# A change to a kernel

A Trainium2 kernel in Tile. Each change is traced through the code before it is run; then its result is given, and at the end why.

## The inputs

From the reference program:

~~~python
D_MODEL = 1024
BATCH = 1
SEQ = 1024
DEPTH = 4
N_MIXERS = 4
EPS = 1e-6
CONV_WIDTH = 1024
CONV_K = 3
FOX_HEADS = 8
FOX_HEAD_DIM = 128
FOX_WIDTH = FOX_HEADS * FOX_HEAD_DIM
Q_BLOCK = 128
GDN_HEADS = 8
GDN_HEAD_DIM = 128
GDN_WIDTH = GDN_HEADS * GDN_HEAD_DIM
GDN_CONV_K = 4
GDN_CHUNK = 64
SWA_HEADS = 16
SWA_KV_HEADS = 4
SWA_GROUP = SWA_HEADS // SWA_KV_HEADS
SWA_HEAD_DIM = 64
SWA_WIDTH = SWA_HEADS * SWA_HEAD_DIM
SWA_KV_WIDTH = SWA_KV_HEADS * SWA_HEAD_DIM
WINDOW = 128
ROPE_THETA = 10000.0
N_CONV_LAYERS = (DEPTH + 3) // 4
N_FOX_LAYERS = (DEPTH + 2) // 4
N_GDN_LAYERS = (DEPTH + 1) // 4
N_SWA_LAYERS = DEPTH // 4
kernel_name = "hybrid_interleaved_mixers"
_drawn_inputs = setup_inputs
def setup_inputs(seed: int = 0) -> dict:
    key = jax.random.key(seed)
    ks = jax.random.split(key, 24)
    f32 = jnp.float32
    D = D_MODEL
    def lin(k, shape):
        return jax.random.normal(k, shape, f32) * (shape[-2] ** -0.5)
    x = jax.random.normal(ks[0], (BATCH, SEQ, D), f32)
    offset = jax.random.randint(ks[1], (BATCH, 1), 0, 1024, dtype=jnp.int32)
    positions = offset + jnp.arange(SEQ, dtype=jnp.int32)[None, :]
    norm_w = 1.0 + 0.1 * jax.random.normal(ks[2], (DEPTH, D), f32)
    final_norm_w = 1.0 + 0.1 * jax.random.normal(ks[3], (D,), f32)
    conv_w_in = lin(ks[4], (N_CONV_LAYERS, D, 4 * CONV_WIDTH))
    conv_w_conv = jax.random.normal(ks[5], (N_CONV_LAYERS, CONV_K, CONV_WIDTH), f32) * (CONV_K ** -0.5)
    conv_w_out = lin(ks[6], (N_CONV_LAYERS, CONV_WIDTH, D))
    fox_w_in = lin(ks[7], (N_FOX_LAYERS, D, 4 * FOX_WIDTH + FOX_HEADS))
    fox_b_f = jax.random.uniform(ks[8], (N_FOX_LAYERS, FOX_HEADS), f32, 1.0, 5.0)
    fox_w_out = lin(ks[9], (N_FOX_LAYERS, FOX_WIDTH, D))
    gdn_w_in = lin(ks[10], (N_GDN_LAYERS, D, 4 * GDN_WIDTH + 2 * GDN_HEADS))
    gdn_w_conv = jax.random.normal(ks[11], (N_GDN_LAYERS, GDN_CONV_K, 3 * GDN_WIDTH), f32) * (GDN_CONV_K ** -0.5)
    gdn_a_log = jnp.log(jax.random.uniform(ks[12], (N_GDN_LAYERS, GDN_HEADS), f32, 1.0, 16.0))
    dt = jnp.exp(jax.random.uniform(ks[13], (N_GDN_LAYERS, GDN_HEADS), f32, math.log(1e-3), math.log(1e-1)))
    gdn_dt_bias = dt + jnp.log(-jnp.expm1(-dt))
    gdn_norm_w = 1.0 + 0.1 * jax.random.normal(ks[14], (N_GDN_LAYERS, GDN_HEAD_DIM), f32)
    gdn_w_out = lin(ks[15], (N_GDN_LAYERS, GDN_WIDTH, D))
    swa_w_in = lin(ks[16], (N_SWA_LAYERS, D, 2 * SWA_WIDTH + 2 * SWA_KV_WIDTH))
    swa_sinks = 0.5 * jax.random.normal(ks[17], (N_SWA_LAYERS, SWA_HEADS), f32)
    swa_w_out = lin(ks[18], (N_SWA_LAYERS, SWA_WIDTH, D))
    return {"x": x, "positions": positions, "norm_w": norm_w, "final_norm_w": final_norm_w,
            "conv_w_in": conv_w_in, "conv_w_conv": conv_w_conv, "conv_w_out": conv_w_out,
            "fox_w_in": fox_w_in, "fox_b_f": fox_b_f, "fox_w_out": fox_w_out,
            "gdn_w_in": gdn_w_in, "gdn_w_conv": gdn_w_conv, "gdn_a_log": gdn_a_log, "gdn_dt_bias": gdn_dt_bias,
            "gdn_norm_w": gdn_norm_w, "gdn_w_out": gdn_w_out,
            "swa_w_in": swa_w_in, "swa_sinks": swa_sinks, "swa_w_out": swa_w_out}
def setup_inputs(seed=0):
    import zlib
    import numpy as np
    out = dict(_drawn_inputs(seed))
    spreads = {}
    factors = {'swa_sinks': 22.402}
    for name, (base, spread) in spreads.items():
        noise = np.random.default_rng([zlib.crc32(name.encode()), seed]).standard_normal(out[name].shape)
        drawn = base * np.exp(spread * noise) if base else spread * noise
        out[name] = __import__('jax').numpy.asarray(drawn.astype(out[name].dtype))
    for name, factor in factors.items():
        out[name] = (out[name] * factor).astype(out[name].dtype)
    return out
~~~

## The kernel

This version passes the check below. Parts that the changes do not touch are left out, as marked.

~~~python
import itertools
import math
from contextlib import ExitStack
import numpy as np
import concourse.bass as bass
import concourse.tile as tile
from concourse import bass_utils, mybir
from concourse.masks import make_identity
from concourse._compat import with_exitstack
F32 = mybir.dt.float32
F32R = mybir.dt.float32r
I32 = mybir.dt.int32
# ... lines 13 to 17 left out
P = 128
D = 1024
S = 1024
NC_ = D // P
NH = 2
HT = S // NH
# ... lines 24 to 27 left out
def finish(steps):
    while True:
# ... lines 30 to 33 left out
class Core:
    def __init__(self, ctx, tc, a):
# ... lines 36 to 40 left out
        self.wp = ec(tc.tile_pool(name="wp", bufs=1))
        self.wk = ec(tc.tile_pool(name="wk", bufs=1))
# ... lines 43 to 45 left out
        self.hhi = [[self.act.tile([P, HT], F32R, name=f"hhi{c}_{h}") for h in range(NH)] for c in range(NC_)]
        self.hlo = [[self.act.tile([P, HT], F32R, name=f"hlo{c}_{h}") for h in range(NH)] for c in range(NC_)]
        self.Y = [[self.act.tile([P, HT], F32, name=f"y{c}_{h}") for h in range(NH)] for c in range(NC_)]
        self.xd = [[self.dram.tile([P, HT], F32, name=f"xd{c}_{h}") for h in range(NH)] for c in range(NC_)]
# ... lines 50 to 59 left out
    def params(self):
        nc, a = self.nc, self.a
        rows = [("norm_w", 4 * NC_), ("conv_w_conv", 3 * NC_), ("gdn_norm_w", 1), ("final_norm_w", NC_)]
        nr = sum(r for _, r in rows)
        prow = self.tmp("hf", 2)[:nr, :P]
        self.pcol, at = {}, 0
# ... lines 66 to 70 left out
        taps = self.tmp("hf", 2)[:96, :P]
# ... lines 72 to 87 left out
    def psum(self, tag, bufs=None):
        n = {"pj": 3, "tr": 2}.get(tag, 1) if bufs is None else bufs
        return self.ps.tile([P, 512], F32, name="ps_" + tag, tag=tag, bufs=n)
    def load_w(self, src, cols=P, eng=None):
        return [self.load_wk(src[j * 512:(j + 1) * 512, :], cols, eng) for j in range(2)]
    def load_wk(self, src, cols, eng=None):
        return self.split_w(self.raw_wk(src, cols), cols, eng)
    def raw_wk(self, src, cols):
        raw = self.wp.tile([P, 4, P], F32, name="wraw", bufs=3)
        self.nc.sync.dma_start(out=raw[:, :, :cols], in_=src.rearrange("(c p) n -> p c n", p=P))
        return raw
    def split_w(self, raw, cols, eng=None):
        nc = self.nc
        hi = self.wp.tile([P, 4, P], F32R, name="whi", bufs=WB)
        lo = self.wp.tile([P, 4, P], F32R, name="wlo", bufs=WB)
        nc.scalar.copy(hi[:, :, :cols], raw[:, :, :cols])
        (eng or nc.gpsimd).tensor_tensor(lo[:, :, :cols], raw[:, :, :cols], hi[:, :, :cols].bitcast(F32), op=ALU.subtract)
        return hi, lo
    def proj(self, w, half, m=P):
        return finish(self.proj_steps(w, half, m))
    def proj_steps(self, w, half, m=P, ps=None, cs=range(NC_)):
        nc = self.nc
        ps = self.psum("pj") if ps is None else ps
        for c in cs:
            hi, lo = w[c // 4]
            hi, lo = hi[:, c % 4, :m], lo[:, c % 4, :m]
            xhi, xlo = self.hhi[c][half], self.hlo[c][half]
            nc.tensor.matmul(ps[:m, :], hi, xhi, start=(c == 0), stop=False)
            nc.tensor.matmul(ps[:m, :], hi, xlo, start=False, stop=False)
            nc.tensor.matmul(ps[:m, :], lo, xhi, start=False, stop=(c == NC_ - 1))
            yield 64
        return ps
    def tmp(self, name, bufs=1):
        return self.wk.tile([P, HT], F32, name=name, tag=name, bufs=bufs)
    def gate2(self, w, c, half):
        finish(self.gate2_steps(w, c, half))
    def gate2_steps(self, w, c, half):
        nc = self.nc
        ps = yield from self.proj_steps(w, half)
        y = self.Y[c][half]
        nc.scalar.activation(y, ps, AF.Tanh, scale=0.5)
        nc.vector.scalar_tensor_tensor(y, y, 1.0, ps, op0=ALU.add, op1=ALU.mult)
    def split_y(self, c, half):
        nc = self.nc
        y = self.Y[c][half]
        nc.scalar.copy(self.hhi[c][half], y)
        nc.vector.tensor_tensor(self.hlo[c][half], y, self.hhi[c][half].bitcast(F32), op=ALU.subtract)
    def rstd_from(self, ssq_ps, n):
        nc = self.nc
        ms = self.small.tile([P, 8], F32, name="ms")
        nc.vector.tensor_scalar(ms[:, :n], ssq_ps, 1.0 / D, EPS, op0=ALU.mult, op1=ALU.add)
        rs = self.small.tile([P, 8], F32, name="rs")
        nc.gpsimd.tensor_tensor(rs[:, :n], ms[:, :n], self.mhalf[:, :n], op=ALU.pow)
        return rs
    def rms_rows(self, rs):
        nc = self.nc
        dg = self.tmp("acc").rearrange("p (b k) -> p b k", k=P)
        nc.vector.tensor_tensor(
            dg, self.ident[:, :].unsqueeze(1).broadcast_to([P, 4, P]),
            rs[:, 0:4].unsqueeze(2).broadcast_to([P, 4, P]), op=ALU.mult)
        rb = self.psum("tr")
        nc.tensor.matmul(rb, self.ones, dg[:, :, :], start=True, stop=True)
        return rb
    def norm_half(self, layer, half, rs):
        nc = self.nc
        rb = self.rms_rows(rs)
        for c in range(NC_):
            hf = self.tmp("hf", 2)
            nc.vector.scalar_tensor_tensor(
                hf, self.Y[c][half], self.col("norm_w", layer * NC_ + c), rb, op0=ALU.mult, op1=ALU.mult)
            nc.scalar.copy(self.hhi[c][half], hf)
            eng = nc.gpsimd if c % 2 else nc.vector
            eng.tensor_tensor(self.hlo[c][half], hf, self.hhi[c][half].bitcast(F32), op=ALU.subtract)
    def start(self, layer, wsrc, st):
        nc = self.nc
        x = self.a["x"]
        E = mybir.EngineType
        scratch = itertools.cycle(("t", "cs", "sz"))
        xb, raws = [], []
        for b in range(8):
            xb.append(st.tile([P, D], F32, name="xb", bufs=8))
            n = 2 if b == 3 else 1
            for q in range(n):
                qs = slice(q * D // n, (q + 1) * D // n)
                nc.sync.dma_start(out=xb[b][:, qs], in_=x[0, b * P:(b + 1) * P, qs])
            if b == 3:
                prow = self.params()
            for i in {3: (0, 1, 2), 7: (3,)}.get(b, ()) if wsrc else ():
                raws.append(self.raw_wk(wsrc[i // 2][i % 2 * 512:(i % 2 + 1) * 512, :], P))
        self.pre = []
        ssqs, rss, pts = [], [], [{}, {}]
        def stats(half, b, qs, q):
            src = xb[half * 4 + b][:, qs]
            jk = st.tile([P, D], mybir.dt.bfloat16, name=f"jk{q}", bufs=1)[:, qs]
            ssq = ssqs[half][:, b, q:q + 1]
            if q:
                nc.vector.tensor_tensor_reduce(jk, src, src, 1.0, 0.0, ALU.mult, ALU.add, ssq)
            else:
# ... lines 186 to 197 left out
        with self.tc.manual_schedule(engines={E.PE, E.Activation, E.DVE}):
            for half in range(NH):
                ssqs.append(self.small.tile([P, 4, 2], F32, name="ssq"))
            for c, t in enumerate(("sc", "sc", "ov", "pj", "pj", "pj")):
# ... lines 202 to 217 left out
            for half in range(NH):
                lows = []
                for c in range(NC_ + 1):
                    if c < NC_:
                        hf = st.tile([P, HT], F32, name=next(scratch), bufs=2)
                        nc.vector.scalar_tensor_tensor(
                            hf, self.Y[c][half], self.col("norm_w", layer * NC_ + c), rb, op0=ALU.mult, op1=ALU.mult)
                        nc.scalar.copy(self.hhi[c][half], hf)
                        arrive(half, c + (2 if half else AHEAD))
                        lows.append((c, hf))
                    if c:
                        e, hf = lows.pop(0)
                        nc.vector.tensor_tensor(self.hlo[e][half], hf, self.hhi[e][half].bitcast(F32), op=ALU.subtract)
# ... lines 231 to 241 left out
    def residual(self, c):
        for half in range(NH):
            self.nc.sync.dma_start(out=self.xd[c][half], in_=self.Y[c][half])
    def out_half(self, half, wload, nxt, last):
        nc = self.nc
        acc = self.tmp("acc")
# ... lines 248 to 250 left out
        for fo in range(0 if half else 3):
            w = wload(fo)
            early.append((w, (yield from self.proj_steps(w, half, cs=range(NC_ - 1)))))
        if early:
            yield 0
        for fo in range(NC_):
            xr = self.tmp("xr", 2)
            nc.sync.dma_start(out=xr, in_=self.xd[fo][half])
            if early:
                w, ps = early.pop(0)
                ps = yield from self.proj_steps(w, half, ps=ps, cs=(NC_ - 1,))
            else:
                ps = yield from self.proj_steps(wload(fo), half)
            y = self.Y[fo][half]
            nc.vector.tensor_tensor(y, ps, xr, op=ALU.add)
            if not last:
                nc.sync.dma_start(out=self.xd[fo][half], in_=y)
            if fo == 0:
                nc.scalar.activation(acc, y, AF.Square)
            else:
                sq = self.tmp("hf", 2)
                nc.scalar.activation(sq, y, AF.Square)
                nc.vector.tensor_tensor(acc, acc, sq, op=ALU.add)
            if last:
                nc.scalar.mul(y, y, self.col("final_norm_w", fo))
            if last and fo == 4:
                for b in range(4):
                    ots[b] = self.fin.tile([P, D], F32, name="ot", bufs=8)
                    pt = self.out_rows(half, b, 0)
                    if b % 2:
# ... lines 281 to 293 stand in the diff
        pts = [self.out_rows(half, b, 1) for b in range(4)]
        for q in range(2):
            for b in range(4):
                t0 = half * HT + b * P
                r = rs[:, b:b + 1]
                o = ots[b][:, q * 512:(q + 1) * 512]
                src = pts[b] if q else o
                if b % 2:
                    nc.scalar.mul(o, src, r)
                else:
                    nc.vector.tensor_scalar(o, src, r, None, op0=ALU.mult)
                nc.sync.dma_start(out=out[0, t0:t0 + P, q * 512:(q + 1) * 512], in_=o)
    def out_rows(self, half, b, q):
        pt = self.psum("tr") if b % 2 else self.psum("sc", 2)
        for c in range(4):
            self.nc.tensor.transpose(pt[:, c * P:(c + 1) * P], self.Y[q * 4 + c][half][:, b * P:(b + 1) * P], self.ident)
        return pt
def layer_conv(k, out):
    nc = k.nc
    w_in = k.a["conv_w_in"][0]
    with k.tc.tile_pool(name="cv", bufs=2) as p:
        k.start(0, [w_in[:, j * 1024:j * 1024 + P] for j in (1, 2)], p)
        for f in range(NC_):
            names = ("c", "v", "b", "z")
            off = {"b": 0, "c": 1, "v": 2, "z": 3}
            w = {}
            for n in names:
                c0 = off[n] * 1024 + f * P
                w[n] = k.pre.pop(0) if k.pre else k.load_w(w_in[:, c0:c0 + P])
# ... lines 323 to 344 left out
            def one_z(h, t):
                ps = k.proj(w["z"], h)
                if f == NC_ - 1:
                    for c in range(f):
                        k.split_y(c, h)
# ... lines 350 to 368 left out
            else:
                for h in range(2):
                    one_b(h, t[h])
                    one_z(h, t[h])
                    k.split_y(f, h)
    yield
def layer_fox(k, out):
# ... lines 376 to 378 left out
    wload = lambda j, hd: k.load_w(w_in[:, j * 1024 + hd * P:j * 1024 + (hd + 1) * P])
    with k.tc.tile_pool(name="fx", bufs=1) as p:
        def keys(w, h):
            ps = yield from k.proj_steps(w, h)
            hi = p.tile([P, HT], F32R, name="khi", bufs=3)
            lo = p.tile([P, HT], F32R, name="klo", bufs=3)
            nc.scalar.copy(hi, ps)
            nc.vector.tensor_tensor(lo, ps, hi.bitcast(F32), op=ALU.subtract)
            return hi, lo
        def queries(w, h):
            ps = yield from k.proj_steps(w, h)
            hi = p.tile([P, HT], F32R, name="qhi", bufs=2)
            lo = p.tile([P, HT], F32R, name="qlo", bufs=2)
            nc.scalar.mul(hi, ps, -sc)
            nc.vector.scalar_tensor_tensor(lo, ps, -sc, hi.bitcast(F32), op0=ALU.mult, op1=ALU.subtract)
            return hi, lo
        def wvalues(hd):
            w = []
            c0 = 2048 + hd * P
            for j in range(4):
                rows = w_in[j * 256:(j + 1) * 256, :].rearrange("(c p) n -> p c n", p=P)
                if hd:
                    raw = k.wp.tile([P, 2, 256], F32, name="wraw", bufs=3)
                    hi = k.wp.tile([P, 2, 256], F32R, name="whi", bufs=WB)
# ... lines 403 to 411 left out
                nc.gpsimd.tensor_tensor(lo, raw, hi.bitcast(F32), op=ALU.subtract)
                w.append((hi, lo))
            return w
        def values(w, b, fl):
# ... lines 416 to 418 left out
            for c in range(NC_):
                xhi, xlo = k.hhi[c][b // 4][:, tok], k.hlo[c][b // 4][:, tok]
# ... lines 421 to 427 left out
            nc.vector.scalar_tensor_tensor(lo, ps[:, 0:256], 0.5, hi.bitcast(F32), op0=ALU.mult, op1=ALU.subtract)
# ... lines 429 to 431 left out
        wk_, wq = wload(1, 0), wload(0, 0)
        ks0 = [(yield from keys(wk_, 0))]
        qs0 = [(yield from queries(wq, 0))]
# ... lines 435 to 443 left out
        def gates():
# ... lines 445 to 448 left out
            nc.vector.scalar_tensor_tensor(fl, fl, 0.0, ab, op0=ALU.min, op1=ALU.subtract)
# ... lines 450 to 461 left out
        for hd in range(8):
            if hd == 0:
                ks, qs = ks0, qs0
                wv = wvalues(0)
                ks.append(finish(keys(wk_, 1)))
                qs.append(finish(queries(wq, 1)))
                vs = [values(wv, b, fl) for b in range(8)]
                gates()
            else:
                wk_, wq = wload(1, hd), wload(0, hd)
                ks = [finish(keys(wk_, h)) for h in range(NH)]
                qs = [finish(queries(wq, h)) for h in range(NH)]
# ... lines 474 to 481 left out
            wz = wload(3, hd)
            for h in range(NH):
                k.gate2(wz, hd, h)
                if hd == 7:
                    for c in range(7):
                        k.split_y(c, h)
            for j in range(4):
# ... lines 489 to 493 left out
                for kk in range(j + 1):
# ... lines 495 to 510 left out
                    nc.vector.tensor_tensor(lo[:, :at], pt[:, :at], hi[:, :at].bitcast(F32), op=ALU.subtract)
# ... lines 512 to 520 left out
                if hd == 7 and j % 2 == 1:
                    k.split_y(7, j // 2)
def fox_probs(k, p, i, qs, ks, c_b, c_m):
# ... lines 524 to 553 left out
    for t, (lg, w) in enumerate(out):
# ... lines 555 to 560 left out
    return [lg for lg, _ in out]
def rope_tables(k, p):
    nc = k.nc
    tabs = [[k.dram.tile([P, HT], F32, name=f"tab{j}_{h}") for h in range(NH)] for j in range(2)]
# ... lines 565 to 571 left out
    for h in range(NH):
# ... lines 573 to 592 left out
def layer_swa(k, out):
    nc = k.nc
    w_in = k.a["swa_w_in"][0]
    with k.tc.tile_pool(name="sw", bufs=1) as p:
        tab = [[p.tile([P, HT], F32, name=f"rt{j}_{h}") for h in range(NH)] for j in range(2)]
        for h in range(NH):
# ... lines 599 to 609 left out
        def rope(w, h, scale):
            ps = yield from k.proj_steps(w, h)
            a = p.tile([P, HT], F32, name="ra", bufs=2)
            if scale == 1.0:
                nc.scalar.copy(a, ps)
            else:
                nc.scalar.mul(a, ps, scale)
            b = p.tile([P, HT], F32, name="rb", bufs=1)
            for d0, s0 in ((0, 32), (32, 0), (64, 96), (96, 64)):
                nc.sync.dma_start(out=b[d0:d0 + 32, :], in_=a[s0:s0 + 32, :])
            nc.gpsimd.tensor_tensor(a, a, tab[0][h], op=ALU.mult)
            nc.vector.tensor_tensor(b, b, tab[1][h], op=ALU.mult)
            nc.vector.tensor_tensor(a, a, b, op=ALU.add)
            return a
        vv = [p.tile([P, 4, P], F32R, name=f"vv{b}") for b in range(8)]
        def values(half):
            for b in range(4 * half, 4 * half + 4):
                ps = k.psum("pj")[:, :256]
                tok = slice((b % 4) * P, (b % 4 + 1) * P)
                for c in range(NC_):
                    xhi, xlo = k.hhi[c][half][:, tok], k.hlo[c][half][:, tok]
                    hi, lo = wv[c // 2][0][:, c % 2, :], wv[c // 2][1][:, c % 2, :]
                    nc.tensor.matmul(ps, xhi, hi, start=(c == 0), stop=False)
                    nc.tensor.matmul(ps, xhi, lo, start=False, stop=False)
                    nc.tensor.matmul(ps, xlo, hi, start=False, stop=(c == NC_ - 1))
                pv4 = ps.rearrange("p (v d) -> p v d", d=64)
                nc.scalar.mul(vv[b][:, :, 0:64], pv4, 0.5)
                nc.vector.scalar_tensor_tensor(vv[b][:, :, 64:128], pv4, 0.5, vv[b][:, :, 0:64].bitcast(F32),
                                               op0=ALU.mult, op1=ALU.subtract)
        def keys(w, h):
            ka[h] = yield from rope(w, h, 1.0)
        def split_keys(m, h):
            a = ka[h]
            kh = [p.tile([P, HT], F32R, name=f"kh{v}_{h}") for v in range(2)]
            kl = p.tile([P, HT], F32R, name=f"kl_{h}")
            for u in range(2):
                src = slice(u * 64, u * 64 + 64)
                for o in range(2):
                    eng = nc.scalar.copy if o else nc.vector.tensor_copy
                    eng(kh[u][o * 64:o * 64 + 64, :], a[src, :])
                nc.vector.tensor_tensor(kl[src, :], a[src, :], kh[u][src, :].bitcast(F32), op=ALU.subtract)
            kk[m, h] = kh, kl
        def queries(w, g, h):
            odd = g // 2 % 2
            a = yield from rope(w, h, -0.125)
            pair = []
            for u in range(2):
                q = p.tile([P, HT], F32R, name="qst", bufs=4)
                src = slice(u * 64, u * 64 + 64)
                hs = slice(odd * 64, odd * 64 + 64)
                ls = slice(64 - odd * 64, 128 - odd * 64)
                nc.scalar.copy(q[hs, :], a[src, :])
                if u == odd:
                    hsrc = q[hs, :]
                else:
                    hr = p.tile([P, HT], F32R, name="hr", bufs=1)
                    nc.vector.tensor_copy(hr[src, :], a[src, :])
                    hsrc = hr[src, :]
                nc.vector.tensor_tensor(q[ls, :], a[src, :], hsrc.bitcast(F32), op=ALU.subtract)
                pair.append(q)
            qs[g, h] = pair
        wload = lambda c0: k.load_w(w_in[:, c0:c0 + P])
        ka, kk, qs, wz = {}, {}, {}, {}
        def window(g):
            n = g + 1
            yield from k.gate2_steps(wz[g], g, 1)
            if n == 8:
                return
            yield from queries(wq[n], n, 0)
            if n < 7:
                wq[n + 1] = wload((n + 1) * P)
            yield from queries(wq[n], n, 1)
            if n % 4 == 0:
                wk_ = wload(1024 + n // 4 * P)
                for h in range(NH):
                    yield from keys(wk_, h)
            wz[n] = wload(1536 + n * P)
            yield from k.gate2_steps(wz[n], n, 0)
        wk_ = wload(1024)
        wq = {0: wload(0)}
        for h in range(NH):
            yield from keys(wk_, h)
            split_keys(0, h)
            yield from queries(wq[0], 0, h)
        wv = []
        for j in range(4):
            raw = k.wp.tile([P, 2, 256], F32, name="wraw", bufs=3)
            nc.sync.dma_start(out=raw, in_=w_in[j * 256:(j + 1) * 256, 1280:1536].rearrange("(c p) n -> p c n", p=P))
            hi = k.wp.tile([P, 2, 256], F32R, name="whi", bufs=WB)
            lo = k.wp.tile([P, 2, 256], F32R, name="wlo", bufs=WB)
            nc.scalar.copy(hi, raw)
            nc.gpsimd.tensor_tensor(lo, raw, hi.bitcast(F32), op=ALU.subtract)
            wv.append((hi, lo))
        for h in range(NH):
            values(h)
        wz[0] = wload(1536)
        finish(k.gate2_steps(wz[0], 0, 0))
        wq[1] = wload(P)
        with k.tc.manual_schedule(engines={mybir.EngineType.PE}):
            blks = {}
            def stage(n):
                if n in blks and next(blks[n], None) == "end":
                    del blks[n]
            def slot(fill, units):
                bud[0] += units
                while bud[0] > 0:
                    if fill is out and held[0]:
                        bud[0] = 0
                        return
                    c = next(fill, None)
                    if not c:
                        held[0], bud[0] = c == 0, 0
                        return c is None
                    bud[0] -= c
            bud, held = [0], [False]
            for n in range(64 + 4):
                g, i = n // 8, n % 8
                if i == 0 and g < 8:
                    if n:
                        finish(fill)
                    fill, bud[0] = window(g), 0
                if n == 64:
                    for c in range(7):
                        k.split_y(c, 1)
                if n < 64:
                    blks[n] = swa_block(k, p, g, i, qs[g, i // 4], kk, vv, sk, band)
                for s in range(3):
                    stage(n - (0, 2, 3)[s])
                    if n == 31 and s == 0:
                        for h in range(NH):
                            split_keys(1, h)
                    if s == 2:
                        stage(n - 4)
                        if n == 63:
                            k.split_y(7, 0)
                            held[0] = False
                    if g < 7:
                        slot(fill, 2 * 64 if g == 3 else 4 * 64 // 3)
                    elif g == 7:
                        if n * 3 + s < 56 * 3 + 7:
                            k.split_y(n * 3 + s - 56 * 3, 0)
                        if slot(fill, 85):
                            fill = out
                    elif n < 66:
                        slot(out, 64)
        k.split_y(7, 1)
def swa_block(k, p, g, i, q, kk, vv, sk, band):
    nc = k.nc
    kv = g // 2
    hs = slice((kv % 2) * 64, (kv % 2) * 64 + 64)
    qsl = slice((i % 4) * P, (i % 4 + 1) * P)
    kbs = [i - 1, i] if i else [0]
    n = len(kbs) * P
    ps = k.psum("sc", 2).rearrange("p (u n) -> p u n", u=2)
    lg = p.tile([P, HT], F32, name="lg", bufs=3).rearrange("p (u n) -> p u n", u=2)
    st = k.small.tile([P, 4, 2], F32, name="st", bufs=6)
    runs = []
    for kb in kbs:
        if runs and runs[-1][0] == kb // 4:
            runs[-1][2] += P
        else:
            runs.append([kb // 4, (kb % 4) * P, P])
    for u in range(2):
        at = 0
        for h, k0, w in runs:
            kh, kl = kk[g // 4, h]
            nc.tensor.matmul(ps[:, u, at:at + w], q[u][:, qsl], kh[kv % 2][:, k0:k0 + w], start=True, stop=False)
            nc.tensor.matmul(ps[:, u, at:at + w], q[u][hs, qsl], kl[hs, k0:k0 + w], start=False, stop=True)
            at += w
    for u in range(2):
# ... lines 780 to 798 left out
    nc.vector.tensor_tensor(lo[:, :2 * n], pt[:, :2 * n], hi[:, :2 * n].bitcast(F32), op=ALU.subtract)
    yield
    ov = k.psum("ov")
    for j, kb in enumerate(kbs):
# ... lines 803 to 814 left out
class Gdn:
    def __init__(self, k, p):
# ... lines 817 to 819 left out
        dt = lambda nm: [[k.dram.tile([P, HT], F32, name=f"{nm}{hd}_{h}") for h in range(NH)] for hd in range(8)]
        self.kT_d, self.kd_d, self.E_d = dt("gkT"), dt("gkd"), dt("gE")
        self.LT_d = [[k.dram.tile([4 * 129, P], F32, name=f"gLT{hd}_{h}") for h in range(NH)] for hd in range(8)]
        self.T_d = [[k.dram.tile([P, 32 * 32], F32, name=f"gT{b}_{t}") for t in range(2)] for b in range(2)]
# ... lines 824 to 826 left out
    def gate_setup(self):
# ... lines 828 to 839 left out
        self.br_d = [[k.dram.tile([1, HT], F32, name=f"gbr{hd}_{h}") for h in range(NH)] for hd in range(8)]
# ... lines 841 to 843 left out
    def gates(self):
# ... lines 845 to 847 left out
        for h in range(NH):
            ps = yield from k.proj_steps(self.wg, h, 16)
# ... lines 850 to 856 left out
        tmp = p.tile([P, 8, 8, 8], F32, name="qT", bufs=2)
        x, e, wt, q, eg = (tmp[:, i] for i in range(5))
# ... lines 859 to 867 left out
        nc.vector.scalar_tensor_tensor(wt, wt, -1.0, e, op0=ALU.add, op1=ALU.subtract)
# ... lines 869 to 871 left out
        nc.vector.tensor_tensor(x, x, e, op=ALU.subtract)
# ... lines 873 to 878 left out
        G = tmp[:, 5]
# ... lines 880 to 883 left out
        nc.vector.tensor_tensor(flat(cols[:, 3]), ps[:, 64:128], flat(G), op=ALU.subtract)
# ... lines 885 to 887 left out
        for i, src in enumerate((G, eg)):
            nc.tensor.transpose(ps[0:64, 128 + i * P:128 + (i + 1) * P], flat(src), k.ident)
        for i, dst in enumerate((self.g_d, self.eg_d)):
# ... lines 891 to 900 left out
    def conv_steps(self, w, grp, h, name, bufs, cut=False):
        k, p, nc = self.k, self.p, self.nc
        ps = yield from k.proj_steps(w, h)
# ... lines 904 to 914 left out
        for j, eng in ((2, nc.vector), (1, nc.vector), (0, nc.vector)):
            eng.scalar_tensor_tensor(u, cb[:, j:j + HT], tap(j), u, op0=ALU.mult, op1=ALU.add)
# ... lines 917 to 952 left out
    def keys(self, hd, h, w):
        k, p, nc = self.k, self.p, self.nc
        b4 = lambda t: t.rearrange("p (c d) -> p c d", d=P)
        kr = yield from self.conv_steps(w, 8 + hd, h, "kT", NB, cut=True)
        yield
        nc.sync.dma_start(out=self.kT_d[hd][h], in_=kr)
        yield
        pt = self.to_tokens(kr)
        rk = self.sumsq(pt, "rk")
        nc.vector.tensor_scalar(rk, rk, EPS, None, op0=ALU.add)
        nc.gpsimd.tensor_tensor(rk, rk, k.mhalf[:, 0:4], op=ALU.pow)
        kq = p.tile([P, 4, 4], F32, name="kq", bufs=3)
        nc.vector.tensor_tensor(kq, self.cols[:, :, hd, h * 4:(h + 1) * 4],
                                rk.unsqueeze(1).broadcast_to([P, 4, 4]), op=ALU.mult)
        yield
        kd = p.tile([P, 4, P], F32, name="vb", bufs=2)
        for c in range(4):
            nc.scalar.mul(kd[:, c, :], pt[:, c, :], kq[:, 3, c:c + 1])
        nc.sync.dma_start(out=self.kd_d[hd][h], in_=kd)
        nc.gpsimd.tensor_copy(self.kg[:, hd * 2 + h, :], kq[:, 2, :])
        E = self.E.pop((hd, h))
        nc.gpsimd.tensor_tensor(b4(E), b4(E), rk.unsqueeze(2).broadcast_to([P, 4, P]), op=ALU.mult)
        nc.sync.dma_start(out=self.E_d[hd][h], in_=E)
        yield
        pb = k.psum("ov")
        nc.tensor.transpose(pb[0:4, 0:P], kq[:, 0, :], k.ident)
        row = p.tile([P, P], F32, name="sn", bufs=3)[0:4]
        nc.scalar.copy(row, pb[0:4, 0:P])
        nc.sync.dma_start(out=self.br_d[hd][h].rearrange("o (c t) -> (o c) t", t=P), in_=row)
        yield
        br = p.tile([P, HT], F32, name="qT", bufs=2)
        nc.sync.dma_start(out=br, in_=self.br_d[hd][h].broadcast_to([P, HT]))
        yield
        nc.gpsimd.tensor_tensor(br, br, E, op=ALU.mult)
        yield
        pa = k.psum("sc", 2)
        for c in range(4):
            cs = slice(c * P, (c + 1) * P)
            nc.tensor.matmul(pa[:, cs], kr[:, cs], kr[:, cs], start=True, stop=True)
        LT = p.tile([P, HT], F32, name="LT", bufs=3)
        nc.vector.tensor_tensor(LT, pa, br, op=ALU.mult)
        nc.sync.dma_start(out=self.chunks(self.LT_d[hd][h]), in_=LT.rearrange("p (c i) -> p c i", i=P))
        yield
        self.blocks(hd, h)
        yield
# ... lines 998 to 1002 left out
        at = (hd % 4) * 32 + h * 16
# ... lines 1004 to 1028 left out
    def advance(self, b, n):
        if b not in self.sol:
            self.sol[b] = self.solve(b, self.U)
        for _ in range(n):
# ... lines 1033 to 1086 left out
    def wload(self, j, hd):
        if hd < 8:
            self.w[j] = self.k.load_w(self.w_in[:, j * 1024 + hd * P:j * 1024 + (hd + 1) * P])
    def prepare(self, hd, h):
        k, p, nc = self.k, self.p, self.nc
        hs = slice(h * HT, (h + 1) * HT)
        LT, TT, T1, kT = self.ahead.pop(0)
# ... lines 1094 to 1098 left out
        def mixed(steps, vals, every):
            n = 0
            while True:
# ... lines 1102 to 1106 left out
                if n == vals:
                    yield from self.values()
                if every and n % every == 0:
                    yield from itertools.islice(mg, 1)
        first = hd == 0
        q = yield from mixed(self.conv_steps(self.w[0], hd, h, "qT", 2), LAG, 0 if first else 2)
        if h:
            self.wload(0, hd + 1)
        if not first:
            yield from mg
        v = yield from mixed(self.conv_steps(self.w[2], 16 + hd, h, "cv", 2), 0, 2)
        yield from mg
        if h:
            self.wload(2, hd + 1)
# ... lines 1121 to 1138 left out
        for v, hd, h in self.vals:
            vb = self.p.tile([P, 4, P], F32, name="vb", bufs=2)
            self.nc.vector.tensor_tensor(vb, self.to_tokens(v), self.colb(0, hd, h), op=ALU.mult)
            self.prep[hd, h].append(vb)
            yield 43
        self.vals = []
    def kd_load(self, n):
        if n < 64:
            kd = self.p.tile([P, P], F32, name="kd", bufs=3)
            self.nc.sync.dma_start(out=kd, in_=self.kd_d[n // 8][n // 4 % 2][:, (n % 4) * P:(n % 4 + 1) * P])
            self.kds.append(kd)
    def scan(self, hd, h):
        k, p, nc = self.k, self.p, self.nc
        kT, TT, qd, sq, QK, vb = self.prep.pop((hd, h))
        st = self.st if h else None
        so = p.tile([P, 4], F32, name="so", bufs=2)
        late = []
        for c in range(4):
            cs = slice(c * P, (c + 1) * P)
            n = h * 4 + c
            self.kd_load(hd * 8 + n + 2)
            kd = self.kds.pop(0)
            ps = k.psum("sc", 2)
            if st is None:
                r = vb[:, c, :]
            else:
                nc.tensor.matmul(ps[:, 0:P], kT[:, cs], st, start=True, stop=True)
# ... lines 1166 to 1178 stand in the diff
                sn = p.tile([P, P], F32, name="sn", bufs=3)
                if st is None:
                    ins = nc.vector.tensor_copy(sn, ps[:, 2 * P:3 * P])
                else:
                    ins = nc.vector.scalar_tensor_tensor(sn, st, self.egl[:, hd, n:n + 1],
                                                         ps[:, 2 * P:3 * P], op0=ALU.mult, op1=ALU.add)
                with k.tc.issue_after(ins.ins):
                    self.advance(1, 1)
            late.append((c, st, vn))
            if c == 0:
                if self.tail:
                    yield from self.tail()
                ov = k.psum("ov")
            else:
                for e, s0, v0 in late:
                    es = slice(e * P, (e + 1) * P)
                    if s0 is not None:
                        nc.tensor.matmul(ov[:, es], qd[:, es], s0, start=True, stop=False)
                    nc.tensor.matmul(ov[:, es], QK[:, es], v0, start=(s0 is None), stop=True)
                for e, _, _ in late:
                    es = slice(e * P, (e + 1) * P)
                    jk = p.tile([P, P], F32, name="jk", bufs=1)
# ... lines 1201 to 1207 stand in the diff
        os_ = p.tile([P, 4, P], F32, name="os", bufs=1)
        nc.vector.tensor_tensor(os_, ov.rearrange("p (c d) -> p c d", d=P), so.unsqueeze(2).broadcast_to([P, 4, P]),
                                op=ALU.mult)
        def tail():
            pt = self.to_tokens(os_.rearrange("p c d -> p (c d)"))
            y = k.Y[hd][h]
            nc.vector.scalar_tensor_tensor(y, pt.rearrange("p c d -> p (c d)"), self.won, y, op0=ALU.mult, op1=ALU.mult)
            if hd == 7:
                k.split_y(7, h)
            yield
        self.tail = tail
FILL = 1300
# ... lines 1220 to 1225 stand in the diff
        g.E = {}
        g.prep, g.kds, g.ahead, g.w, g.vals, g.tail, g.sol = {}, [], [], {}, [], None, {}
        run = lambda it: [None for _ in it]
        zs = {}
        none = iter(())
        def zraw(c, j):
            raw = p.tile([P, 4, P], F32, name="LT", bufs=3) if j else p.tile([P, 4, P], F32, name="os")
            k.nc.sync.dma_start(out=raw, in_=g.w_in[j * 512:(j + 1) * 512, 3 * 1024 + c * P:3 * 1024 + (c + 1) * P]
                                .rearrange("(c p) n -> p c n", p=P))
            return raw
        def zsplit(c, raw):
            hi = p.tile([P, 4, P], F32R, name="cv", bufs=2)
            lo = p.tile([P, 4, P], F32R, name="QK", bufs=2)
            k.nc.scalar.copy(hi, raw)
            k.nc.gpsimd.tensor_tensor(lo, raw, hi.bitcast(F32), op=ALU.subtract)
            zs.setdefault(c, []).append((hi, lo))
        raws = []
        def gate(c, h):
            load = h and c < 7
            if load:
                raws.append(zraw(c + 1, 1))
            for i, u in enumerate(k.gate2_steps(zs[c], c, h)):
                if i == 0 and not h and 0 < c < 7:
                    raws.append(zraw(c + 1, 0))
                if load and i % 4 == 3:
                    zsplit(c + 1, raws.pop(0))
                yield u
        for c in range(2):
            zs[c] = k.load_w(g.w_in[:, 3 * 1024 + c * P:3 * 1024 + (c + 1) * P])
        yield from gate(0, 0)
        half = gate(1, 0)
        for _ in range(2):
# ... lines 1258 to 1260 left out
        def take(it, n=1):
            for _ in range(n):
# ... lines 1263 to 1266 left out
        with k.tc.manual_schedule(engines={E_.PE}):
            other = k.gate2_steps(zs[0], 0, 1)
            for _ in range(8):
# ... lines 1270 to 1275 left out
            zfill = itertools.chain(gate(1, 1), *(gate(c, h) for c in range(2, 8) for h in range(NH)))
            g.wload(1, 0)
            fill = itertools.chain(*(g.prepare(i // 2, i % 2) for i in range(16)),
                                   itertools.islice(out, 6), g.values(), out)
            stages[0] = g.keys(0, 0, g.w[1])
# ... lines 1281 to 1290 left out
            def step(n):
                hd, h = n // 2, n % 2
                dec = decs.pop(0)
                if n < 16:
                    cur = stages[n] = g.keys(hd, h, g.w[1])
# ... lines 1296 to 1299 left out
                if n < 15 and h:
                    wraw = kraw.pop(0)
# ... lines 1302 to 1320 left out
                if n < 16:
                    take(cur)
                decs.append(g.decay((n + 1) // 2, (n + 1) % 2) if n < 15 else none)
                take(decs[0])
                stage(n - 2)
                stage(n - 1)
                if 10 <= n < 16:
                    g.advance(0, 3)
                if n == 14:
                    g.wload(0, 0)
                if n == 15:
                    g.wload(2, 0)
            decs = [g.decay(0, 1)]
            take(decs[0])
            kraw = [[k.raw_wk(g.w_in[j * 512:(j + 1) * 512, 1024 + P:1024 + 2 * P], P) for j in range(2)]]
            with k.tc.manual_schedule(engines={E_.Activation, E_.Pool}):
                for n in range(1, 16):
                    step(n)
            g.ahead.append(g.loads(0, 0))
            for j in range(2):
                g.kd_load(j)
            step(16)
            step(17)
            stage(15)
            take(zfill, 30)
            g.advance(1, 24)
            done = 0
# ... lines 1348 to 1362 stand in the diff
            for c in range(7):
                k.split_y(c, 1)
    yield
W_OUT = {0: "conv_w_out", 1: "fox_w_out", 2: "gdn_w_out", 3: "swa_w_out"}
LAYERS = {0: layer_conv, 1: layer_fox, 2: layer_gdn, 3: layer_swa}
@with_exitstack
def hybrid(ctx, tc, layers, *aps):
    a = dict(zip(_INS + ["rope_cols", "out"], aps))
    k = Core(ctx, tc, a)
    if layers[0] != 0:
        with tc.tile_pool(name="st", bufs=1) as p:
            k.start(layers[0], None, p)
            for c in range(NC_):
                k.residual(c)
    if 3 in layers and 0 not in layers:
        with tc.tile_pool(name="rt", bufs=1) as p:
            rope_tables(k, p)
    outs, body = [], []
    for i, l in enumerate(layers):
        last = i == len(layers) - 1
        wload = lambda fo, l=l: k.load_w(a[W_OUT[l]][0, :, fo * P:(fo + 1) * P])
        outs.append([k.out_half(half, wload, None if last else layers[i + 1], last) for half in range(NH)])
        body.append(LAYERS[l](k, outs[i][0]))
    for i, (first, second) in enumerate(outs):
        finish(body[i])
        if i == len(layers) - 1:
            k.fin = ctx.enter_context(tc.tile_pool(name="fin", bufs=1))
            body.append(iter(()))
        with tc.manual_schedule(engines={mybir.EngineType.PE}):
            for steps, other in ((first, second), (second, body[i + 1])):
                for c in steps:
                    for _ in range(-c):
# ... lines 1395 to 1401 left out
    half = 32
# ... lines 1403 to 1405 left out
def kernel(**inputs):
    import concourse.bacc as _bacc
    from concourse.bass_utils import run_bass_kernel_spmd as _run
# ... lines 1409 to 1417 left out
    for i, (shape, dtype) in enumerate(_OUTS):
# ... lines 1419 to 1423 left out
~~~

## The check

Each version is built for the chip and then run in the instruction-level simulator with its race detector on. The run must end, and the outputs must be finite and agree with the reference within bounds. A version can fail by a data race, a semaphore race, a deadlock, NaN or inf, wrong values, a read of memory that it has not written, or a refusal by the build. The simulator fills memory that was never written with NaN and refuses most reads of bytes that still belong to an earlier tile. Tile gives a tile its slot at its first write; tiles of one tag take their slots in the order in which the code first writes them, while other ready work may be reordered; a deadlock over slots is found when the kernel is built.

## Change 1, to the kernel above

~~~diff
--- before.py
+++ after.py
@@ -281,13 +281,13 @@
                         nc.scalar.copy(ots[b][:, 0:512], pt)
                     else:
                         nc.vector.tensor_copy(ots[b][:, 0:512], pt)
-        yield -3
+        yield -4
         st = self.psum("ov")
         for b in range(4):
             nc.tensor.matmul(st[:, b:b + 1], acc[:, b * P:(b + 1) * P], self.ones[:, 0:1], start=True, stop=True)
         rs = self.rstd_from(st[:, 0:4], 4)
         if not last:
-            yield -4
+            yield -5
             self.norm_half(nxt, half, rs)
             yield -3
             return
@@ -1166,13 +1166,13 @@
                 r = p.tile([P, P], F32, name="r", bufs=2)
                 nc.vector.scalar_tensor_tensor(r, ps[:, 0:P], self.kg[:, hd * 2 + h, c:c + 1], vb[:, c, :],
                                                op0=ALU.mult, op1=ALU.add)
-            yield
+            yield W1
             nc.tensor.matmul(ps[:, P:2 * P], TT[:, c, :], r, start=True, stop=True)
             vn = p.tile([P, P], F32, name="vn", bufs=3)
             ins = nc.vector.tensor_copy(vn, ps[:, P:2 * P])
             with k.tc.issue_after(ins.ins):
                 self.advance(1, 1)
-            yield
+            yield W2
             sn = None
             if n < 7:
                 nc.tensor.matmul(ps[:, 2 * P:3 * P], kd, vn, start=True, stop=True)
@@ -1201,7 +1201,7 @@
                     nc.scalar.activation(jk, ov[:, es], AF.Square, accum_out=so[:, e:e + 1])
                 late = []
             st = sn
-            yield
+            yield W3
         self.st = st
         nc.vector.scalar_tensor_tensor(so, so, 1.0 / 128.0, sq, op0=ALU.mult, op1=ALU.add)
         nc.gpsimd.tensor_tensor(so, so, k.mhalf[:, 0:4], op=ALU.pow)
@@ -1220,6 +1220,7 @@
 HOPS = 13
 ZF = 5
 LAG = 5
+W1, W2, W3 = 25, 0, -25
 def layer_gdn(k, out):
     with k.tc.tile_pool(name="gd", bufs=1) as p:
         g = Gdn(k, p)
@@ -1348,15 +1349,16 @@
             for i in range(16):
                 while len(g.prep.get((i // 2, i % 2), ())) < 6:
                     next(fill)
-                for j, _ in enumerate(g.scan(i // 2, i % 2)):
+                for j, extra in enumerate(g.scan(i // 2, i % 2)):
                     if i == 14 and j < 7:
                         k.split_y(j, 0)
-                    while done < FILL // HOPS:
+                    quota = FILL // HOPS + (extra or 0)
+                    while done < quota:
                         c = next(fill)
                         done += c
                         if c == 0:
                             assert i == 15 and j > 3
-                    done -= FILL // HOPS
+                    done -= quota
             for _ in range(3):
                 next(out)
             run(g.tail())
~~~

### Trace

1. The diff, hunk by hunk.
 - `out_half`: `yield -3` becomes `yield -4` before the `st` matmuls; `yield -4` becomes `yield -5` before `norm_half`. Nearby tags are `acc` (the default `bufs=1` of `tmp`), `hf`, `xr`, PSUM `ov`, `tr`, `pj`.
 - `Gdn.scan`: the three bare yields per chunk now give `W1`, `W2`, `W3`. Nearby tags are `sc`, `ov`, `vn`, `sn`, `r`.
 - Module constants: `W1, W2, W3 = 25, 0, -25`.
 - `layer_gdn`: the fill loop uses `quota = FILL // HOPS + (extra or 0)` in place of the constant. No buffer or shape changes.

2. The new names. `W1`, `W2`, `W3` are module globals, set before `scan` runs. The tail's bare `yield`, passed on by `yield from self.tail()`, gives `None`, and `(extra or 0)` makes that 0. The base is 1300 // 13 = 100, so the quotas are 125, 100 and 75. For c = 0 the order is j=0 `W1`, j=1 `W2`, j=2 tail, j=3 `W3`; c = 1 takes j=4..6, and c = 3 ends at j=12. That is 13 hops with a tail, 12 for the first scan.

3. Does the fill drift over a scan? Each chunk sums to 25 + 0 - 25 = 0, so a scan still totals 1300 with a tail. `done -= quota` carries the same remainder out of every chunk's last hop as a constant quota would for the same steps. In the middle of a chunk the quota is at most 25 units further ahead, less than half of one 64-unit projection step. Any single step can move by one hop and no more.

4. Can that move cross the assertion `assert i == 15 and j > 3`? `scan(15)` starts only when `prep` for 15 has six entries. The sixth is `vb`, which `values()` appends, and for scan 15 that is the `g.values()` after `islice(out, 6)`. If the fill stands just there, the early phase has 21 - 6 = 15 steps left, 960 units, and the zero comes near j=9. The prepare lines that fix the exact lead are left out. With the fill at that earliest forced point a 25-unit shift does not bring the zero to j ≤ 3. A larger lead cannot be formed from the printed lines.

5. Can an early `out` step read a chunk before it is split? `k.split_y(j, 0)` runs at i=14 for j=0..6 before that hop's fill. The first six `out` steps read chunks 0 to 5 of half 0. They follow the whole of `prepare(15)`, so they come late in scan 14 or after it unless the lead is large. Chunk 7 is split in the tail run at j=2 of scan 15, and its first `out` read follows the zero, at j > 3 by the assertion. This part is unlikely to fail. The PSUM use in prepare's left-out lines is not judged.

6. Now the first hunk. The driver is `for steps, other in ((first, second), (second, body[i + 1])): for c in steps: for _ in range(-c):`. A positive yield gives an empty range; a negative one runs the inner body -c times. The body of that loop is left out. The consistent reading of the printed head, with `other` bound in it, is one step of `other` per trip. With `first` as `steps`, `other` is `second`, the half-1 `out_half`.

7. How far does `second` get before `first` runs `norm_half`? Before the change: 3 trips, then the `st` matmuls and `rstd_from`, then 4 trips, 7 in all. After the change: 4 + 5 = 9. For half 1, `range(0 if half else 3)` is empty, so no early steps and no `yield 0` occur. `second` goes straight to fo=0 and `yield from k.proj_steps(wload(fo), half)`, whose loop over c = 0..7 yields 64 after each c. Trips 1 to 8 therefore stop at c = 0..7. With 7 trips, `second` stands after c=6 and has written nothing past the projection. With 9, trip 9 resumes after the c=7 yield, returns `ps`, and runs the whole tail of fo=0.

8. What does trip 9 write? In order: `y`, possibly the DMA to `xd`, then, as fo == 0, `nc.scalar.activation(acc, y, AF.Square)`. That is the first write to `second`'s `acc = self.tmp("acc")`. It then starts fo=1 and stops at its c=0. The tag `acc` has `bufs=1`. Is the slot free then? `first`'s own `acc` is last read by `nc.tensor.matmul(st[:, b:b + 1], acc[:, b * P:(b + 1) * P], ...)`, which is written between the two negative yields, before trip 9. So `second`'s `acc` gets the slot, and that alone is harmless.

9. Who wants the tag next? `first` resumes after its 9th trip with `self.norm_half(nxt, half, rs)`, and `rms_rows` begins `dg = self.tmp("acc")`, written by `nc.vector.tensor_tensor(dg, ...)`. It has the same tag and the same single slot. In code order the first writes are now: `first`'s `acc`, `second`'s `acc`, then `dg`. So `dg` must wait for the release of `second`'s `acc`.

10. When is `second`'s `acc` released? Its accesses go on through `nc.vector.tensor_tensor(acc, acc, sq, op=ALU.add)` for fo = 1..7 and end at `second`'s own `st` matmuls, which stand after fo=7. All of those are written after `first`'s `norm_half`. On the other side, `rms_rows` issues `nc.tensor.matmul(rb, self.ones, dg[:, :, :], ...)` on TensorE right after `dg`.

11. Can the scheduler escape by moving `second`'s matmuls ahead of the `rb` matmul? The loop runs under `with tc.manual_schedule(engines={mybir.EngineType.PE})`, so TensorE keeps code order; the Trainium skill also says that MATMULs start and complete in program order. So `rb` waits for `dg`, `dg` for the release of `second`'s `acc`, and that release for TensorE instructions queued behind `rb`. This is a closed cycle.

12. Did the cycle exist with 7 trips? No: `second` then first wrote `acc` only after `dg` had been written and read by `rb`, since two more trips were needed. `yield -3` after `norm_half` gives trips 8 to 10, where the write at trip 9 finds `dg` releasable by work already issued. The limit before `norm_half` is 8 trips.

13. Does the case arise? The driver covers every entry of `outs`, and `if not last` holds for any layer but the last. With several layers the first `out_half` pair already meets it. Steps of `first` taken early inside `layer_gdn` or `layer_swa` do not advance `second`. For the pair (`second`, `body[i + 1]`) nine trips enter the next layer; in fox they finish `keys(wk_, 0)`, which reads half 0, already normed. No further fault is needed there.

14. Weighing. The quota change is balanced and most likely harmless. The yield change is met on every schedule: the single `acc` slot goes to `second` before `first`'s `dg`, and TensorE's fixed order prevents its release. No wrong value can appear, since the slot wait cannot be satisfied while the kernel is being built. The one unseen piece is the inner body of the trip loop. The forecast is a slot deadlock found by the build.

Verdict before the run: it deadlocks (chance of passing: 4 in 100).

### Result

The version deadlocked.

~~~text
DeadlockException: Deadlock detected!
Tile whi_3245 (needed by I-3247, InstTensorCopy from kernel.py::103) is waiting for a slot of tag 'whi' (without tag= or offset=, a tile's tag is its name) of pool 'wp' (bufs=6); all of that tag's slots are held by whi_3077, whi_3083, whi_3157, whi_3163, whi_3201, whi_3207.
Tile acc_3091 (needed by I-3092, InstTensorTensor from kernel.py::145) is waiting for a slot of tag 'acc' (without tag= or offset=, a tile's tag is its name) of pool 'wk' (bufs=1); all of that tag's slots are held by acc_3021.
Tile xr_3197 (needed by I-3198, InstDMACopy from kernel.py::258) is waiting for a slot of tag 'xr' (without tag= or offset=, a tile's tag is its name) of pool 'wk' (bufs=2); all of that tag's slots are held by xr_3073, xr_3153.
Tile wraw_3293 (needed by I-3294, InstDMACopy from kernel.py::97) is waiting for a slot of tag 'wraw' (without tag= or offset=, a tile's tag is its name) of pool 'wp' (bufs=3); all of that tag's slots are held by wraw_3243, wraw_3249, wraw_3287.
If the tiles on a line above must be live at the same time, raise bufs= for their tag or give some of them another tag.
  line 1422, in kernel: with tile.TileContext(nc, schedule_with_timeline_sim=True) as tc:
~~~

## Trying a fix

Steps 7 to 11 found it: `acc_3021` is `second`'s `acc`, first written on trip 9; `acc_3091` is `dg`, whose write I-3092 at line 145 waits. The `whi`, `xr` and `wraw` lines follow. Trips before `norm_half` must total 8; 4 + 4 keeps the longer first wait.

~~~diff
--- before.py
+++ after.py
@@ -288,5 +288,5 @@
         rs = self.rstd_from(st[:, 0:4], 4)
         if not last:
-            yield -5
+            yield -4
             self.norm_half(nxt, half, rs)
             yield -3
~~~

With 4 + 4 trips, `second` stops after c=7 of fo=0, before its first `acc` write; `dg` takes the slot and `rb` frees it for trip 9. No space is added. The `assert` in the fill loop runs while the code is traced, before the scheduling that raised the message, so the quotas have passed it. What remains is a slot cycle in the scan, from the shifted fill or in left-out lines, hidden by this one. Chance of passing: 86 in 100.

The patched version passed the check.

The patched version passed, so the slot cycle is gone and the quotas hold in the same run; it was not run on a chip. The patch cures the fault and gives up one trip, 4 + 4 in place of 4 + 5. The try says trips "must total 8": at most 8 is the limit, as the 7 before the change show. It also reads `acc_3021` as `second`'s flatly; that rests on the driver's left-out inner body.

## Why change 1 failed

Tiles of one tag are first written in code order, so a single slot given to a later holder must be releasable by work that is not queued behind its next waiter. Here `acc` has `bufs=1` and `manual_schedule` fixes TensorE's order. Before the change, 3 + 4 trips ended ahead of half 1's first `acc` write, and nothing else kept `dg` in front of it.

On a chip. The build stops while the instructions are being ordered, so no program exists and nothing reaches a chip.

The trace in hindsight. The forecast was right. Steps 7 to 11 decided it and hold. Step 12's limit of 8 trips agrees with the patched version's passing 4 + 4.

Step 6 rested on the left-out inner body of the driver; the results fit its reading. Steps 4 and 5 left the lead of the fill open because of left-out prepare lines. The patched version keeps `W1, W2, W3 = 25, 0, -25` and passed, so the assertion holds with these quotas; how much lead remains is not shown.

To carry over. When a change moves how many steps of one generator run before another resumes under a fixed TensorE order, count the trips to the first writes of every tag both use, against its `bufs`. Where a tile must wait for a slot, check that no use the holder's release needs is queued behind an instruction that waits for that tile.
